# Two-layer trunk: retention, forget-gated softmax attention and gated feed-forwards

A Trainium2 kernel in Tile, and a series of changes to it. Each change is traced through the code, then its result is given.

The kernel runs two layers over 512 tokens of width 1024, kept transposed in eight `xs` tiles: a gated feed-forward, a mixer with four retention heads and eight softmax heads, and a second feed-forward. Operands are split into float32r high and low parts, and TensorE builds most products from three matmuls accumulated in PSUM. `ffn_group` computes the feed-forward input product with a seven-product block scheme, whose weight tiles move through tags that `next_places` rotates. ScalarE evaluates activations and high parts, VectorE most low parts and combinations, GpSimd powers, accumulating loads and some low parts. Tiles of one tag share a fixed number of slots, a tile waits for a slot at its first write, and generated semaphores order the engines by the tiles they read and write.

## The inputs

The reference program's inputs, by name, type and shape:

~~~text
x: float32 [1, 512, 1024]
norm_ffn1: float32 [2, 1024]
w_ffn1_in: float32 [2, 1024, 5632]
w_ffn1_out: float32 [2, 2816, 1024]
norm_mix: float32 [2, 1024]
w_in: float32 [2, 1024, 5640]
b_forget: float32 [2, 8]
ret_norm: float32 [2, 512]
w_o_ret: float32 [2, 512, 1024]
w_o_fox: float32 [2, 512, 1024]
w_out: float32 [2, 1024, 1024]
norm_ffn2: float32 [2, 1024]
w_ffn2_in: float32 [2, 1024, 5632]
w_ffn2_out: float32 [2, 2816, 1024]
norm_final: float32 [1024]
~~~

## The kernel

This version passes the check below.

~~~python
from contextlib import ExitStack
import concourse.bass as bass
from concourse import mybir
from concourse._compat import with_exitstack
F32 = mybir.dt.float32
FR = mybir.dt.float32r
AF = mybir.ActivationFunctionType
ALU = mybir.AluOpType
AX = mybir.AxisListType
PSUM = bass.MemoryType.PSUM
DRAM = bass.MemoryType.DRAM
P = 128
T = 512
D = 1024
KD = D // P
TB = T // P
DEPTH = 2
DFF = 2816
NFF = DFF // P
FF_PARTS = (((0, 4), (4, 4)), ((8, 4), (12, 4)), ((16, 2), (18, 4)))
FF_FIRST = (((2, 4),), ((6, 4), (10, 4)), ((14, 4), (18, 4)))
FF_PAIRED = (((0, 4), (4, 2)), ((6, 4), (10, 4)), ((14, 4), (18, 4)))
RH = 4
FH = 8
FD = 64
EPS = 1e-6
NEG = -1e30
C_RQ, C_RK, C_RV, C_RG = 0, 512, 1024, 1536
C_FQ, C_FK, C_FV, C_FF = 2048, 2560, 3072, 3584
C_GR, C_GF = 3592, 4616
SLOTS = {
    "x": 8, "g": 6, "r": 3, "a": 8, "p": 3, "t": 5,
}
PAIRS = {"xh": 8, "v": 4, "o": 4, "y": 4, "qk": 4}
WB = 3
@with_exitstack
def trunk(
    ctx: ExitStack,
    tc,
    x,
    norm_ffn1,
    w_ffn1_in,
    w_ffn1_out,
    norm_mix,
    w_in,
    b_forget,
    ret_norm,
    w_o_ret,
    w_o_fox,
    w_out,
    norm_ffn2,
    w_ffn2_in,
    w_ffn2_out,
    norm_final,
    c_cos,
    c_sin,
    c_decay,
    c_mask,
    c_ident,
    out,
):
    nc = tc.nc
    V, S, G, PE = nc.vector, nc.scalar, nc.gpsimd, nc.tensor
    const = ctx.enter_context(tc.tile_pool(name="const", bufs=1))
    wp = ctx.enter_context(tc.tile_pool(name="wp", bufs=1))
    sp = ctx.enter_context(tc.tile_pool(name="sp", bufs=1))
    tp = ctx.enter_context(tc.tile_pool(name="tp", bufs=2))
    dp = ctx.enter_context(tc.tile_pool(name="dp", bufs=2, space=DRAM))
    ps = ctx.enter_context(tc.tile_pool(name="ps", bufs=1, space=PSUM))
    def st(tag, name, dt=F32):
        return sp.tile([P, T], dt, tag=tag, bufs=SLOTS[tag], name=name)
    def st2(tag, name, dt=FR):
        return sp.tile([P, 2 * T], dt, tag=tag, bufs=PAIRS[tag], name=name)
    def hl(tag, name):
        t = st2(tag, name)
        return t[:, 0:T], t[:, T:2 * T]
    def wide(name, dt=F32):
        return sp.tile([P, 10 * P], dt, tag="wide", bufs=3, name=name)
    def small(shape, name, dt=F32, bufs=2):
        return tp.tile(shape, dt, tag=name, bufs=bufs, name=name)
    def pst(tag, bufs, name):
        return ps.tile([P, T], F32, tag=tag, bufs=bufs, name=name)
    def acc(name, other=False):
        return pst("lg", 2, name) if other else pst("acc", 3, name)
    def load(dst, src):
        nc.sync.dma_start(dst, src)
    ident = const.tile([P, P], F32, name="ident")
    load(ident, c_ident)
    NV = 6 * KD + DEPTH * 4
    gcol = const.tile([P, P], F32, name="gcol")
    ncol = const.tile([P, P], F32, name="ncol")
    ones = const.tile([P, 1], F32, name="ones")
    G.memset(ones, 1.0)
    mhalf = const.tile([P, TB], F32, name="mhalf")
    G.memset(mhalf, -0.5)
    mask = const.tile([P, P], F32, name="mask")
    def gain(n, l, m):
        c = (n * DEPTH + l) * KD + m
        return gcol[:, c:c + 1]
    def ngain(n, l, m):
        c = (n * DEPTH + l) * KD + m
        return ncol[:, c:c + 1]
    def rgain(l, h):
        c = 6 * KD + l * 4 + h
        return gcol[:, c:c + 1]
    def gains(a, b, parts):
        gvec = st("t", "gvec")[:, 0:P]
        G.memset(gvec, 0.0)
        for r, v in parts:
            v = v.rearrange("l (m p) -> (l m) p", p=P)
            load(gvec[r:r + v.shape[0]], v)
        o = pst("pt", 2, "gT")
        PE.transpose(o[:, 0:P], gvec, ident)
        V.tensor_copy(gcol[:, a:b], o[:, a:b])
        V.tensor_scalar(
            out=ncol[:, a:b], in0=o[:, a:b], scalar1=-1.0, scalar2=None, op0=ALU.mult
        )
    def rest_of_constants():
        gains(DEPTH * KD, NV, (
            (DEPTH * KD, norm_mix), (2 * DEPTH * KD, norm_ffn2), (6 * KD, ret_norm),
        ))
        load(mask, c_mask)
    xs = [st("x", f"x{m}") for m in range(KD)]
    xH, xL = [None] * KD, [None] * KD
    sqa = [None, None]
    def split(src, hi, lo, lo_eng=None):
        S.copy(hi, src)
        (lo_eng or V).tensor_tensor(out=lo, in0=src, in1=hi.bitcast(F32), op=ALU.subtract)
    def rows(w, r0, r1, c0, c1):
        return w[r0:r1, c0:c1].rearrange("(k p) c -> p k c", p=P)
    def halves(nm, dims, idx):
        n = dims[0] * dims[1]
        res = []
        for i, a in enumerate(idx):
            h = wp.tile([P, 1024], FR, tag="wH", bufs=WB, name=f"wH_{nm}{i}")
            lo = wp.tile([P, 1024], FR, tag="wL", bufs=WB, name=f"wL_{nm}{i}")
            h3, l3 = (
                x[:, 0:n].rearrange("p (k c) -> p k c", k=dims[0]) for x in (h, lo)
            )
            split(a, h3, l3)
            res.append((h3, l3))
        return res
    def staged(nm, parts, nk, nc_):
        w = wp.tile([P, 2048], F32, tag="wst", bufs=2, name=f"wst_{nm}")
        w = w[:, 0:nk * nc_].rearrange("p (k c) -> p k c", k=nk)
        for ks, cs, src in parts:
            load(w[:, ks, cs], src)
        return w
    ALL = slice(None)
    last_mm = [None]
    def pair(nm, parts, nk=KD):
        w = staged(nm, parts, nk, 2 * P)
        return halves(nm, (nk, P), [w[:, :, j * P:(j + 1) * P] for j in range(2)])
    def cols2(w, c, r0=0, r1=D):
        return [(ALL, ALL, rows(w, r0, r1, c, c + 2 * P))]
    def mm3(o, wh, wl, mh, ml, first, last):
        PE.matmul(o, wh, mh, start=first, stop=False)
        PE.matmul(o, wh, ml, start=False, stop=False)
        PE.matmul(o, wl, mh, start=False, stop=last)
    def proj(o, w, mvH, mvL, k0=0, nk=KD, first=True, last=True):
        h, lo = w
        for k in range(nk):
            mm3(
                o, h[:, k0 + k], lo[:, k0 + k], mvH[k], mvL[k],
                first and k == 0, last and k == nk - 1,
            )
    def proj_tok(o, b, w, k0, nk, last_k, mvH, mvL):
        h, lo = w
        bs = slice(b * P, (b + 1) * P)
        for k in range(nk):
            kk = k0 + k
            PE.matmul(o, mvH[kk][:, bs], h[:, k], start=kk == 0, stop=False)
            PE.matmul(o, mvH[kk][:, bs], lo[:, k], start=False, stop=False)
            last_mm[0] = PE.matmul(
                o, mvL[kk][:, bs], h[:, k], start=False, stop=kk == last_k
            ).ins
    def square(src, i):
        sq = st("r" if i < 2 else "t", "sq")
        S.activation(sq, src, AF.Square)
        if i < 2:
            sqa[i] = sq
        else:
            G.dma_start(sqa[i % 2], sq, accum_op=ALU.add)
        if i == KD - 1:
            V.tensor_tensor(out=sqa[0], in0=sqa[0], in1=sqa[1], op=ALU.add)
    def prep(n, l, m):
        g = gain(n, l, m)
        src = xs[m]
        xH[m], xL[m] = hl("xh", f"xh{m}")
        S.activation(xH[m], src, AF.Copy, scale=g)
        V.scalar_tensor_tensor(
            out=xL[m], in0=src, scalar=g, in1=xH[m].bitcast(F32),
            op0=ALU.mult, op1=ALU.subtract,
        )
        square(src, m)
    forms = {}
    FORM_TAGS = ("y",) * 2 + ("xh",) * 8 + ("o",) * 4
    FIRST_TAGS = ("y",) * 2 + ("o",) * 4 + ("v",) * 4 + ("qk",) * 4
    tags = [None]
    def scaled(h, lo, src, g):
        S.activation(h, src, AF.Copy, scale=g)
        V.scalar_tensor_tensor(
            out=lo, in0=src, scalar=g, in1=h.bitcast(F32), op0=ALU.mult, op1=ALU.subtract
        )
    def prep_forms(n, l, k):
        prep_blocks(n, l, k)
        prep_sums(n, l, k)
        square(xs[k], 2 * k)
        square(xs[k + 4], 2 * k + 1)
    def prep_blocks(n, l, k, first=False):
        if k == 0:
            tags[0] = iter(FIRST_TAGS if first else FORM_TAGS)
            forms.clear()
        x1, x2 = xs[k], xs[k + 4]
        H2 = T // 2
        b2 = st2(next(tags[0]), f"b2_{k}")
        scaled(b2[:, 0:T], b2[:, T:2 * T], x2, gain(n, l, k + 4))
        if k % 2 == 0:
            forms["n1", k // 2] = st2(next(tags[0]), f"n1_{k}")
        n1 = forms["n1", k // 2][:, (k % 2) * T:(k % 2 + 1) * T]
        scaled(n1[:, 0:H2], n1[:, H2:T], x1[:, 0:H2], ngain(n, l, k))
        for q in range(2):
            def at(t, c):
                return t[:, c + q * P:c + (q + 1) * P]
            forms["b21", k, q] = at(b2, 0), at(b2, T)
            forms["b22", k, q] = at(b2, H2), at(b2, T + H2)
            forms["n11", k, q] = at(n1, 0), at(n1, H2)
    def prep_sums(n, l, k):
        x1, x2 = xs[k], xs[k + 4]
        H2 = T // 2
        b1 = st("t", "b1")
        S.activation(b1, x1, AF.Copy, scale=gain(n, l, k))
        mt = wide("mt")[:, 0:2 * T]
        m1, m2, m3, m4 = (mt[:, i * H2:(i + 1) * H2] for i in range(4))
        V.tensor_tensor(out=m1, in0=b1[:, 0:H2], in1=b1[:, H2:T], op=ALU.subtract)
        V.scalar_tensor_tensor(
            out=m2, in0=x2[:, H2:T], scalar=gain(n, l, k + 4), in1=m1, op0=ALU.mult, op1=ALU.add
        )
        V.scalar_tensor_tensor(
            out=m3, in0=x2[:, H2:T], scalar=ngain(n, l, k + 4), in1=b1[:, H2:T],
            op0=ALU.mult, op1=ALU.add,
        )
        V.scalar_tensor_tensor(
            out=m4, in0=x2[:, 0:H2], scalar=gain(n, l, k + 4), in1=m2,
            op0=ALU.mult, op1=ALU.subtract,
        )
        mh, ml = st2(next(tags[0]), f"mh{k}"), st2(next(tags[0]), f"ml{k}")
        split(mt, mh, ml)
        for q in range(2):
            def at(t, c):
                return t[:, c + q * P:c + (q + 1) * P]
            for i in range(4):
                forms[f"m{i + 1}", k, q] = at(mh, i * H2), at(ml, i * H2)
    def to_dram(cols, n, nm):
        o = pst("pt", 2, f"{nm}T")
        PE.transpose(o[0:n, 0:P], cols, ident)
        sb = small([P, P], "rowsT")
        V.tensor_copy(sb[0:n], o[0:n, 0:P])
        d = dp.tile([n, P], F32, tag=f"d{n}", name=f"{nm}_d")
        load(d, sb[0:n])
        return d
    def bcast(row, tag, nm):
        t = st(tag, nm)
        load(t, row.to_broadcast([P, T]))
        return t
    def flat(d):
        return d.rearrange("(o b) t -> o (b t)", o=1)
    def rstd(src, count, nm, tag="pt", bufs=2):
        o = pst(tag, bufs, f"{nm}s")
        for b in range(TB):
            PE.matmul(o[:, b:b + 1], src[:, b * P:(b + 1) * P], ones, start=True, stop=True)
        return rpow(o[:, 0:TB], count, nm)
    def rpow(sums, count, nm):
        n = sums.shape[1]
        ms, r = small([P, n], f"ms{nm}"), small([P, n], f"rs{nm}")
        V.tensor_scalar(
            out=ms, in0=sums, scalar1=1.0 / count, scalar2=EPS, op0=ALU.mult, op1=ALU.add
        )
        G.tensor_tensor(out=r, in0=ms, in1=mhalf[:, 0:n], op=ALU.pow)
        return r
    def stats():
        rtok = rstd(sqa[0], D, "x")
        return rtok, bcast(flat(to_dram(rtok, TB, "r")), "r", "R")
    U_TAGS = ("g",) * 3 + ("p",) + ("a",) * 4
    places = {}
    def new_places(tags):
        places.update(zip(("A12", "A11", "S1", "S3", "A22", "free"), ("wst", "wst") + tags))
    def next_places():
        p = dict(places)
        places.update({
            "A12": p["free"], "A11": p["S1"], "S1": p["S3"], "S3": p["A11"], "A22": p["A12"],
            "free": p["A22"],
        })
    def wtile(w, i):
        tag = w if i % 4 else "y"
        pool, bufs = (wp, WB) if i % 4 else (sp, PAIRS["y"])
        return pool.tile([P, 1024], FR, tag=tag, bufs=bufs, name=f"{w}_{i}")
    ring = [0]
    def ffn_group(w, f, n, todo, rtok, aside):
        cw = n * P
        nk = 1024 // cw
        nh = 4 // nk
        ca, cb = f * P, DFF + f * P
        def v3(t):
            return t.rearrange("p (k c) -> p k c", k=nk)
        def place(nm, tag=None):
            tag = tag or places[nm]
            nm = f"{nm}_{f}"
            if tag == "wst":
                t = wp.tile([P, 2048], F32, tag="wst", bufs=2, name=f"wst_{nm}")
                return [t[:, s * 1024:(s + 1) * 1024] for s in range(nh)]
            if tag == "a":
                return [st("a", f"{nm}_{s}") for s in range(2 * nh)]
            return [st2(tag, f"{nm}_{s}", F32) for s in range(nh)]
        def piece(ts, r, c, s):
            n = 4 // len(ts)
            return (
                ts[s].rearrange("p (k c) -> p k c", k=n),
                rows(w, r + s * n * P, r + (s + 1) * n * P, c, c + cw),
            )
        def plain(ts, r, c):
            for s, t in enumerate(ts):
                load(*piece(ts, r, c, s))
            return ts
        def summed(ts, r0, c0, r1, c1):
            for s, t in enumerate(ts):
                load(*piece(ts, r0, c0, s))
                G.dma_start(*piece(ts, r1, c1, s), accum_op=ALU.add)
            return ts
        K2 = 4 * P
        raw = {}
        raw["A12"] = plain(place("A12"), K2, ca)
        raw["A11"] = plain(place("A11"), 0, ca)
        raw["S1"] = summed(place("S1", aside), 0, cb, K2, cb)
        raw["S3"] = summed(place("S3", aside), 0, ca, 0, cb)
        raw["A22"] = plain(place("A22"), K2, cb)
        next_places()
        def weights(nm):
            res = []
            for s in range(nh):
                h, lo = wtile("wH", ring[0]), wtile("wL", ring[0])
                ring[0] += 1
                ts = raw[nm]
                n = len(ts) // nh
                for i in range(n):
                    c = slice(i * 1024 // n, (i + 1) * 1024 // n)
                    split(ts[s * n + i], h[:, c], lo[:, c])
                res.append((v3(h), v3(lo)))
            return res
        def mm(*args, **kw):
            last_mm[0] = PE.matmul(*args, skip_group_check=True, **kw).ins
        def step(nm, form, banks, first):
            wh = weights(nm)
            for q in range(2):
                o = banks[q][:, 0:cw]
                for k in range(4):
                    h, lo = (x[:, k % nk] for x in wh[k // nk])
                    sh, sl = forms[form, k, q]
                    mm(o, sh, h, start=first and k == 0, stop=False)
                    mm(o, sh, lo, start=False, stop=False)
                    mm(o, sl, h, start=False, stop=k == 3)
        def more(nm, by, out):
            n = max(len(raw[nm]), len(raw[by]))
            def bit(ts, s):
                m = n // len(ts)
                z = ts[0].shape[1] // m
                return ts[s // m][:, s % m * z:(s % m + 1) * z]
            for s in range(n):
                V.tensor_tensor(
                    out=bit(raw[out], s), in0=bit(raw[nm], s), in1=bit(raw[by], s), op=ALU.add
                )
            raw[nm + by] = raw[out]
        def halves_of(t):
            return [t[:, q * T:q * T + cw] for q in range(2)]
        Y = [acc("Y0"), pst("po", 1, "Y1")]
        step("A12", "b21", Y, True)
        X = [acc("X0"), acc("X1")]
        step("A11", "n11", X, True)
        for go in todo[0:1]:
            go()
        c1 = halves_of(wide("c1"))
        for q in range(2):
            S.copy(c1[q], X[q][:, 0:cw])
            V.tensor_tensor(out=c1[q], in0=Y[q][:, 0:cw], in1=c1[q], op=ALU.subtract)
        more("S1", "A11", "A11")
        step("S1A11", "m2", X, False)
        for go in todo[1:]:
            go()
        d = halves_of(wide("d"))
        for q in range(2):
            S.copy(d[q], X[q][:, 0:cw])
        with tc.issue_after(last_mm[0]):
            r = rtok()
        W = [acc("W0", True), acc("W1", True)]
        step("S1", "m1", W, True)
        for q in range(2):
            S.activation(c1[q], c1[q], AF.Silu, scale=r[:, q:q + 1])
        step("S3", "m3", X, False)
        e = [st("t", f"e{q}")[:, 0:cw] for q in range(2)]
        for q in range(2):
            S.copy(e[q], X[q][:, 0:cw])
            V.tensor_tensor(out=e[q], in0=e[q], in1=W[q][:, 0:cw], op=ALU.subtract)
        more("S1A11", "A12", "A12")
        step("S1A11A12", "b22", W, False)
        for q in range(2):
            V.tensor_tensor(out=d[q], in0=W[q][:, 0:cw], in1=d[q], op=ALU.subtract)
            S.activation(d[q], d[q], AF.Silu, scale=r[:, 2 + q:3 + q])
            V.scalar_tensor_tensor(
                out=d[q], in0=e[q], scalar=r[:, 2 + q:3 + q], in1=d[q],
                op0=ALU.mult, op1=ALU.mult,
            )
        step("A22", "m4", X, False)
        for q in range(2):
            V.scalar_tensor_tensor(
                out=c1[q], in0=X[q][:, 0:cw], scalar=r[:, q:q + 1], in1=c1[q],
                op0=ALU.mult, op1=ALU.mult,
            )
        return [c1[0], c1[1], d[0], d[1]]
    def turned(ub, j, u):
        o = pst("pt", 2, "uT")
        for b in range(TB):
            PE.transpose(o[:, b * P:(b + 1) * P], ub[b][:, j * P:(j + 1) * P], ident)
        tag = U_TAGS[len(u)]
        h, lo = st(tag, "uH", FR), st(tag, "uL", FR)
        split(o, h, lo)
        u.append((h, lo))
    def ffn_in(rtok, w, groups, aside, u):
        todo = []
        ring[0] = 0
        for i, (f, n) in enumerate(groups):
            ub = ffn_group(w, f, n, todo, rtok, aside if i == 0 else None)
            todo = [
                lambda ub=ub, js=js: [turned(ub, j, u) for j in js]
                for js in (range(0, n // 2), range(n // 2, n))
            ]
        return todo
    def ffn_plain(w, mk):
        u, sil = [], []
        cha = mk(w, 0)
        chb = mk(w, DFF, True)
        for k in range(4):
            prep_blocks(0, 0, k, True)
        for k in range(2):
            prep_sums(0, 0, k)
        rtok = rpow(sums(), D, "x")
        R = bcast(flat(to_dram(rtok, TB, "r")), "r", "R")
        for jj in range(2):
            o = acc("pa")
            proj(o, cha[jj], xH, xL)
            t = st("t", "t1")
            V.tensor_tensor(out=t, in0=o, in1=R, op=ALU.mult)
            s = st("p", "sil")
            S.activation(s, t, AF.Silu)
            sil.append(s)
        for jj in range(2):
            o = acc("pb", True)
            proj(o, chb[jj], xH, xL)
            t = st("t", "t2")
            V.tensor_tensor(out=t, in0=o, in1=R, op=ALU.mult)
            V.tensor_tensor(out=t, in0=t, in1=sil[jj], op=ALU.mult)
            h, lo = st(U_TAGS[jj], "uH", FR), st(U_TAGS[jj], "uL", FR)
            split(t, h, lo)
            u.append((h, lo))
        for k in range(2, 4):
            prep_sums(0, 0, k)
        return u, rtok
    def lazy(make):
        got = []
        def get():
            if not got:
                got.append(make())
            return got[0]
        return get
    def ffn(l, which, w_i, w_o, done, paired, first=None):
        rtok = lazy(lambda: rstd(sqa[0], D, "x"))
        parts = FF_FIRST if first else FF_PAIRED if paired else FF_PARTS
        new_places(("xh",) * 4 if first else ("v", "v", "qk", "qk"))
        for pi, groups in enumerate(parts):
            last = pi == len(parts) - 1
            u = []
            if first and pi == 0:
                u, rt = ffn_plain(w_i[l], first)
                rtok = lambda: rt
            todo = ffn_in(
                rtok, w_i[l], groups, "a" if pi == 0 and (first or which == 2) else None, u
            )
            if first and pi == 0:
                rest_of_constants()
            f1 = groups[-1][0] + groups[-1][1]
            f0 = 0 if pi == 0 else groups[0][0]
            nf = f1 - f0
            n0 = nf - groups[-1][1]
            for mi in range(KD // 2):
                ms = (mi, mi + 4) if last and paired else (2 * mi, 2 * mi + 1)
                os_ = [acc("po", mi % 2 == 1) for _ in range(2)]
                r0 = f0 * P
                wt = staged(f"o{which}{l}_{f0}_{mi}", [], nf, 2 * P)
                if ms[1] == ms[0] + 1:
                    load(wt, rows(w_o[l], r0, r0 + nf * P, ms[0] * P, (ms[1] + 1) * P))
                else:
                    for jj in range(2):
                        c = slice(jj * P, (jj + 1) * P)
                        load(wt[:, :, c], rows(w_o[l], r0, r0 + nf * P, ms[jj] * P, (ms[jj] + 1) * P))
                for k0, k1 in ((0, n0), (n0, nf)):
                    nk = k1 - k0
                    h, lo = (
                        wp.tile([P, 1024], FR, tag=t, bufs=WB, name=f"{t}_o")[:, 0:nk * 2 * P]
                        .rearrange("p (k c) -> p k c", k=nk) for t in ("wH", "wL")
                    )
                    split(wt[:, k0:k1], h, lo)
                    if mi == 0:
                        for go in todo[0 if k0 == 0 else 1:1 if k0 == 0 else 2]:
                            go()
                    for jj in range(2):
                        c = slice(jj * P, (jj + 1) * P)
                        if mi == 0 and k0:
                            assert len(u) == nf
                        proj(
                            os_[jj], (h[:, :, c], lo[:, :, c]),
                            [x[0] for x in u[k0:k1]], [x[1] for x in u[k0:k1]],
                            nk=nk, first=k0 == 0, last=k1 == nf,
                        )
                for jj in range(2):
                    m = ms[jj]
                    V.scalar_tensor_tensor(
                        out=xs[m], in0=os_[jj], scalar=0.5, in1=xs[m],
                        op0=ALU.mult, op1=ALU.add,
                    )
                    if last and not paired:
                        done(m)
                if last and paired:
                    done(mi)
    def ffn_last(l, w_i, w_o):
        rtok = lazy(lambda: rstd(sqa[0], D, "x"))
        new_places(("v", "v", "qk", "qk"))
        xt = [[None, None] for _ in range(TB)]
        gf = []
        def turn():
            for n in range(2):
                for b in range(TB):
                    xt[b][n] = st("x" if n else "r" if b < 3 else "p", f"xt{b}{n}")
                    o = pst("pt", 2, "xtp")
                    for m in range(4):
                        PE.transpose(
                            o[:, m * P:(m + 1) * P], xs[n * 4 + m][:, b * P:(b + 1) * P], ident
                        )
                    S.copy(xt[b][n], o)
            for n in range(2):
                g = st("x", f"gf{n}")
                load(
                    g, norm_final[n * T:(n + 1) * T].rearrange("(o d) -> o d", o=1).to_broadcast([P, T])
                )
                gf.append(g)
        def add(b, n, o, c0=0, c1=T):
            xv = xt[b][n][:, c0:c1]
            V.scalar_tensor_tensor(
                out=xv, in0=o, scalar=0.5, in1=xv, op0=ALU.mult, op1=ALU.add
            )
            return xv
        ss = [small([P, 4], f"ss{b}", bufs=1) for b in range(TB)]
        def added(b, n, o, c0=0, c1=T, col=0):
            xv = add(b, n, o[:, 0:c1 - c0], c0, c1)
            sq = st("a", "sqf")
            S.activation(sq[:, c0:c1], xv, AF.Square, accum_out=ss[b][:, col:col + 1])
            eng = G if b < TB - 1 else V
            eng.tensor_tensor(out=xv, in0=xv, in1=gf[n][:, c0:c1], op=ALU.mult)
        def finish(b, cols):
            s1 = small([P, 1], "s1")
            V.tensor_reduce(out=s1, in_=ss[b][:, 0:cols], op=ALU.add, axis=AX.X)
            r1 = rpow(s1, D, "f")
            for n in range(2):
                if n == 0:
                    S.activation(xt[b][n], xt[b][n], AF.Copy, scale=r1)
                else:
                    V.tensor_scalar(
                        out=xt[b][n], in0=xt[b][n], scalar1=r1, scalar2=None, op0=ALU.mult
                    )
                load(out[0, b * P:(b + 1) * P, n * T:(n + 1) * T], xt[b][n])
        def units(f0, nf, n):
            for k0 in range(0, nf, 4):
                nk = min(4, nf - k0)
                r0 = (f0 + k0) * P
                w = staged(
                    f"ol_{f0}_{n}_{k0}",
                    [(ALL, ALL, rows(w_o[l], r0, r0 + nk * P, n * T, (n + 1) * T))], nk, T,
                )
                for i in range(0, nk, 2):
                    h, lo = (
                        wtile(t, ring[0]).rearrange("p (k c) -> p k c", k=2) for t in ("wH", "wL")
                    )
                    ring[0] += 1
                    split(w[:, i:i + 2], h, lo)
                    yield k0 + i, h, lo
        for pi, groups in enumerate(FF_PARTS):
            last = pi == len(FF_PARTS) - 1
            u = []
            todo = ffn_in(rtok, w_i[l], groups, None if pi else "a", u)
            f0, nf = groups[0][0], sum(n for _, n in groups)
            def product(o, b, unit, c0=0, c1=T):
                k, h, lo = unit
                bs = slice(b * P, (b + 1) * P)
                for i in range(2):
                    uh, ul = (x[:, bs] for x in u[k + i])
                    hh, ll = h[:, i, c0:c1], lo[:, i, c0:c1]
                    PE.matmul(o, uh, hh, start=k + i == 0, stop=False)
                    PE.matmul(o, uh, ll, start=False, stop=False)
                    PE.matmul(o, ul, hh, start=False, stop=k + i == nf - 1)
            if pi == 0:
                turn()
            for n in range(2):
                if last and n == 1:
                    break
                os_ = [acc(f"po{b}", b % 2 == n) for b in range(TB)]
                for unit in units(f0, nf, n):
                    if todo:
                        todo.pop(0)()
                    for b in range(TB):
                        product(os_[b], b, unit)
                for b in range(TB):
                    if last:
                        added(b, 0, os_[b])
                    else:
                        add(b, n, os_[b])
        kept = list(units(f0, nf, 1))
        os_ = [acc(f"pz{b}", b % 2 == 1) for b in range(2)]
        for unit in kept:
            for b in range(2):
                product(os_[b], b, unit)
        for b in range(2):
            added(b, 1, os_[b], col=1)
            finish(b, 2)
        for b in range(2, TB):
            cs = ((0, T),) if b < TB - 1 else ((0, T // 2), (T // 2, T))
            for i, (c0, c1) in enumerate(cs):
                o = acc(f"pz{b}{i}", (b + i) % 2 == 1)
                for unit in kept:
                    product(o[:, 0:c1 - c0], b, unit, c0, c1)
                added(b, 1, o, c0, c1, col=1 + i)
            finish(b, 1 + len(cs))
    def mix(l):
        w = w_in[l]
        def vproj(c0, nm):
            vH, vL = [], []
            os_ = []
            def part(q):
                if q == 0:
                    os_.extend(acc(f"pv{b}", b == TB - 1) for b in range(TB))
                r0 = q * T
                n = f"{nm}{l}{q}"
                wt = staged(n, [(ALL, ALL, rows(w, r0, r0 + T, c0, c0 + T))], 4, T)
                for i, wh in enumerate(halves(n, (2, T), [wt[:, 0:2], wt[:, 2:4]])):
                    for b in range(TB):
                        proj_tok(os_[b], b, wh, q * 4 + 2 * i, 2, KD - 1, xH, xL)
                if q == 1:
                    for b in range(TB):
                        h, lo = hl("v", "v")
                        S.activation(h, os_[b], AF.Copy, scale=rtok[:, b:b + 1])
                        V.scalar_tensor_tensor(
                            out=lo, in0=os_[b], scalar=rtok[:, b:b + 1], in1=h.bitcast(F32),
                            op0=ALU.mult, op1=ALU.subtract,
                        )
                        vH.append(h)
                        vL.append(lo)
            return vH, vL, [lambda: part(0), lambda: part(1)]
        fvH, fvL, fv_units = vproj(C_FV, "fv")
        rvH, rvL, rv_units = vproj(C_RV, "rv")
        cd = dp.tile([FH, T], F32, tag="dc", name="c_d")
        def forget():
            wf = small([P, KD, FH], "wf")
            load(wf, rows(w, 0, D, C_FF, C_FF + FH))
            bf = small([FH, 1], "bf")
            load(bf, b_forget[l].rearrange("(h o) -> h o", o=1))
            ws = []
            for q in range(2):
                t = st("a", "wfs", FR)
                G.memset(t.bitcast(F32), 0.0)
                t = t.rearrange("p (k c) -> p k c", k=4)
                split(wf[:, 4 * q:4 * q + 4], t[:, :, 0:FH], t[:, :, 32:32 + FH])
                ws.append(t)
            of = pst("po", 1, "of")
            for k in range(KD):
                wk = ws[k // 4][:, k % 4]
                PE.matmul(of, wk, xH[k], start=k == 0, stop=False)
                PE.matmul(of, wk, xL[k], start=False, stop=k == KD - 1)
            z = st("t", "z")[0:FH]
            V.tensor_copy(z, of[32:32 + FH])
            V.tensor_tensor(out=z, in0=of[0:FH], in1=z, op=ALU.add)
            V.tensor_tensor(out=z, in0=z, in1=R[0:FH], op=ALU.mult)
            V.tensor_scalar(out=z, in0=z, scalar1=bf, scalar2=None, op0=ALU.add)
            lz = st("t", "lz")[0:FH]
            V.scalar_tensor_tensor(out=lz, in0=z, scalar=-1.0, in1=z, op0=ALU.mult, op1=ALU.min)
            S.activation(lz, lz, AF.Exp)
            S.activation(lz, lz, AF.Ln, bias=1.0)
            V.scalar_tensor_tensor(out=z, in0=z, scalar=0.0, in1=lz, op0=ALU.min, op1=ALU.subtract)
            one = st("a", "one")[0:FH]
            G.memset(one, 1.0)
            V.tensor_tensor_scan(lz, one, z, 0.0, ALU.mult, ALU.subtract)
            load(cd, lz)
        oH, oL = [None] * 4, [None] * 4
        qs, ks = {}, {}
        def fqk(p):
            got = []
            def fq():
                got.extend(pair(
                    f"fqk{l}{p}",
                    [(ALL, slice(0, P), rows(w, 0, D, C_FQ + p * P, C_FQ + (p + 1) * P)),
                     (ALL, slice(P, 2 * P), rows(w, 0, D, C_FK + p * P, C_FK + (p + 1) * P))],
                ))
                o = acc("pq")
                proj(o, got[0], xH, xL)
                q = st("t", "qt")
                V.scalar_tensor_tensor(
                    out=q, in0=o, scalar=FD ** -0.5, in1=R, op0=ALU.mult, op1=ALU.mult
                )
                qp = hl("qk", "q")
                for hh in range(2):
                    qq = qp[hh]
                    a, b = slice(hh * 64, hh * 64 + 64), slice(64 - hh * 64, 128 - hh * 64)
                    S.copy(qq[a], q[a])
                    G.tensor_tensor(out=qq[b], in0=q[a], in1=qq[a].bitcast(F32), op=ALU.subtract)
                    qs[2 * p + hh] = qq
            def fk():
                o = acc("pk")
                proj(o, got[1], xH, xL)
                for hh in range(2):
                    a = slice(hh * 64, hh * 64 + 64)
                    kd = st("t", f"kd{hh}")
                    for b in (slice(0, 64), slice(64, 128)):
                        V.tensor_tensor(out=kd[b], in0=o[a], in1=R[a], op=ALU.mult)
                    k1, k2 = hl("qk", f"k{hh}")
                    split(kd, k1, k2, G)
                    ks[2 * p + hh] = (k1, k2)
            return [fq, fk]
        soft, pos = {}, {}
        last_exp = []
        def probs(h, i):
            if i == 0:
                neg, diag = bcast(cd[h:h + 1], "a", f"neg{h}"), st("a", f"diag{h}")
                G.tensor_tensor(
                    out=diag.rearrange("p (b t) -> p b t", b=TB),
                    in0=neg.rearrange("p (b t) -> p b t", b=TB),
                    in1=mask.unsqueeze(1).to_broadcast([P, TB, P]), op=ALU.add,
                )
                soft[h] = (wide(f"pr{h}"), neg, diag)
            pr, neg, diag = soft[h]
            k1, k2 = ks[h]
            n = (i + 1) * P
            ts_ = slice(i * P, n)
            lg = pst("lg", 2, "lg")
            PE.matmul(lg[:, :n], qs[h][:, ts_], k1[:, :n], start=True, stop=False)
            PE.matmul(lg[:, :n], qs[h][:, ts_], k2[:, :n], start=False, stop=True)
            o0 = i * (i + 1) // 2 * P
            e = pr[:, o0:o0 + n]
            mn = small([P, 1], "mn", bufs=4)
            low = 3.0e38
            for c0, c1, add in ((0, i * P, neg), (i * P, n, diag)):
                if c1 > c0:
                    V.tensor_tensor_reduce(
                        out=e[:, c0:c1], in0=lg[:, c0:c1], in1=add[:, c0:c1], op0=ALU.add,
                        op1=ALU.min, scale=-1.0, scalar=low, accum_out=mn,
                    )
                    low = mn
            ls = small([P, 1], "ls", bufs=4)
            ins = S.activation(e, e, AF.Exp, bias=mn, scale=-1.0, accum_out=ls)
            last_exp[:] = [ins.ins]
            rl = small([P, 1], "rl", bufs=4)
            V.reciprocal(rl, ls)
            S.activation(e, e, AF.Copy, scale=rl)
        def weigh(h, j):
            p, hh = h // 2, h % 2
            pr = soft[h][0]
            n = T - j * P
            pt = pst("pt", 2, "ptr")
            for i in range(j, TB):
                o0 = (i * (i + 1) // 2 + j) * P
                PE.transpose(pt[:, (i - j) * P:(i - j + 1) * P], pr[:, o0:o0 + P], ident)
            pH, pL = st("a", "pH", FR), st("a", "pL", FR)
            split(pt[:, :n], pH[:, :n], pL[:, :n])
            if j == 0:
                pos[h] = pst("po", 1, "po")
            po = pos[h]
            vs = slice(p * P, (p + 1) * P)
            mm3(
                po[:, j * P:], fvH[j][:, vs], fvL[j][:, vs], pH[:, :n], pL[:, :n],
                j == 0, j == TB - 1,
            )
            if j == TB - 1:
                if hh == 0:
                    oH[p], oL[p] = hl("o", "o")
                r = slice(hh * 64, hh * 64 + 64)
                split(po[r], oH[p][r], oL[p][r])
        gates = {}
        def gated(o, tag, nm):
            t = st(tag, nm)
            V.tensor_tensor(out=t, in0=o, in1=R, op=ALU.mult)
            return t
        def gate(gi, m0):
            got = []
            def one(jj):
                if jj == 0:
                    c0 = (C_GR, C_GF)[gi]
                    got.extend(pair(f"g{l}{gi}{m0}", cols2(w, c0 + m0 * P)))
                o = acc("pg")
                proj(o, got[jj], xH, xL)
                gates[gi, m0 + jj] = gated(o, "g", "gt")
            return [lambda: one(0), lambda: one(1)]
        rot = []
        rqks = {}
        sgs = {}
        yH, yL = [None] * RH, [None] * RH
        def rqk(h):
            got = []
            def one(n):
                if not rot:
                    for nm, src in (("CR", c_cos), ("SR", c_sin)):
                        t = st("r", nm)
                        load(t, src)
                        G.tensor_tensor(out=t, in0=t, in1=R, op=ALU.mult)
                        rot.append(t)
                CR, SR = rot
                if n == 0:
                    got.extend(pair(
                        f"rqk{l}{h}",
                        [(ALL, slice(0, P), rows(w, 0, D, C_RQ + h * P, C_RQ + (h + 1) * P)),
                         (ALL, slice(P, 2 * P), rows(w, 0, D, C_RK + h * P, C_RK + (h + 1) * P))],
                    ))
                o = acc("prq")
                proj(o, got[n], xH, xL)
                a, bb = st("t", "ra"), st("t", "rb")
                V.tensor_tensor(out=a, in0=o, in1=CR, op=ALU.mult)
                V.tensor_tensor(out=bb[0:64], in0=o[64:128], in1=SR[64:128], op=ALU.mult)
                V.tensor_tensor(out=bb[64:128], in0=o[0:64], in1=SR[0:64], op=ALU.mult)
                G.tensor_tensor(out=a, in0=a, in1=bb, op=ALU.add)
                hi, lo = hl("qk", "rq")
                split(a, hi, lo, G)
                rqks[h, n] = (hi, lo)
            return [lambda: one(0), lambda: one(1)]
        def rgate(h0):
            got = []
            def one(jj):
                if jj == 0:
                    got.extend(pair(f"rg{l}{h0}", cols2(w, C_RG + h0 * P)))
                o = acc("prg")
                proj(o, got[jj], xH, xL)
                sgs[h0 + jj] = gated(o, "g", "sg")
            return [lambda: one(0), lambda: one(1)]
        decs = {}
        def retain(h):
            env = {}
            def score(j):
                if j == 0:
                    for hn in (h, h + 1):
                        if hn < RH and hn not in decs:
                            decs[hn] = st("a", "dec")
                            load(decs[hn], c_decay[:, hn])
                    env["ro"] = pst("po", 1, "ro")
                (qH, qL), (kH, kL) = rqks[h, 0], rqks[h, 1]
                js = slice(j * P, (j + 1) * P)
                n = T - j * P
                sc = pst("lg", 2, "sc")
                mm3(sc[:, :n], kH[:, js], kL[:, js], qH[:, j * P:], qL[:, j * P:], True, True)
                s = st("a", "s")
                V.tensor_tensor(out=s[:, :n], in0=sc[:, :n], in1=decs[h][:, :n], op=ALU.mult)
                sH, sL = st("a", "sH", FR), st("a", "sL", FR)
                split(s[:, :n], sH[:, :n], sL[:, :n], G)
                es = slice(h * P, (h + 1) * P)
                mm3(
                    env["ro"][:, j * P:], rvH[j][:, es], rvL[j][:, es], sH[:, :n], sL[:, :n],
                    j == 0, j == TB - 1,
                )
            def post():
                osb = st("p", "osb")
                S.copy(osb, env["ro"])
                sq = st("p", "rsq")
                S.activation(sq, osb, AF.Square)
                rb = bcast(flat(to_dram(rstd(sq, P, "h", "pt", 2), TB, "rr")), "p", "rb")
                V.scalar_tensor_tensor(
                    out=osb, in0=osb, scalar=rgain(l, h), in1=rb, op0=ALU.mult, op1=ALU.mult
                )
                sg = sgs[h]
                S.activation(sg, sg, AF.Silu)
                G.tensor_tensor(out=osb, in0=osb, in1=sg, op=ALU.mult)
                yH[h], yL[h] = hl("y", "y")
                split(osb, yH[h], yL[h], G)
            return [lambda j=j: score(j) for j in range(TB)] + [post]
        def interleave(main, fill):
            done = 0
            for i, f in enumerate(main):
                f()
                upto = (i + 1) * len(fill) // len(main)
                while done < upto:
                    fill[done]()
                    done += 1
        def step(h):
            res = []
            for i in range(TB):
                if h < FH:
                    res.append(lambda i=i: probs(h, i))
                if h > 0:
                    res.append(lambda i=i: weigh(h - 1, i))
            return res
        rv_units[0]()
        with tc.issue_after(last_mm[0]):
            rtok = rstd(sqa[0], D, "x")
            R = bcast(flat(to_dram(rtok, TB, "r")), "r", "R")
        for f in rv_units[1:] + rqk(0):
            f()
        interleave(retain(0), rqk(1) + rgate(0))
        forget()
        interleave(retain(1), rqk(2) + rgate(2))
        interleave(retain(2), rqk(3))
        interleave(retain(3), fv_units)
        for f in fqk(0):
            f()
        interleave(step(0) + step(1), fqk(1))
        interleave(step(2) + step(3), fqk(2) + gate(0, 0))
        interleave(step(4) + step(5), fqk(3) + gate(1, 0))
        interleave(step(6) + step(7) + step(8), gate(0, 2))
        mH, mL = [], []
        def m_pair(m):
            return hl("v" if m < 4 else "qk", f"m{m}")
        for m in range(0, KD, 2):
            for gi in range(2):
                if (gi, m) not in gates:
                    for f in gate(gi, m):
                        f()
            ch = pair(
                f"wo{l}{m}",
                [(slice(0, 4), ALL, rows(w_o_ret[l], 0, 4 * P, m * P, (m + 2) * P)),
                 (slice(4, 8), ALL, rows(w_o_fox[l], 0, 4 * P, m * P, (m + 2) * P))],
            )
            for jj in range(2):
                g0, g1 = gates[0, m + jj], gates[1, m + jj]
                with tc.issue_after(last_exp[0]):
                    S.activation(g0, g0, AF.Sigmoid)
                    S.activation(g1, g1, AF.Sigmoid)
                o2 = acc("pyr", True)
                proj(o2, ch[jj], yH, yL, nk=4)
                V.tensor_tensor(out=g0, in0=o2, in1=g0, op=ALU.mult)
                o1 = acc("pyf", True)
                proj(o1, ch[jj], oH, oL, k0=4, nk=4)
                V.tensor_tensor(out=g1, in0=o1, in1=g1, op=ALU.mult)
                G.tensor_tensor(out=g0, in0=g0, in1=g1, op=ALU.add)
                hi, lo = m_pair(m + jj)
                split(g0, hi, lo, G)
                mH.append(hi)
                mL.append(lo)
        for k in range(KD // 2):
            ch = pair(f"wo2{l}{k}", [
                (ALL, slice(jj * P, (jj + 1) * P),
                 rows(w_out[l], 0, D, (k + 4 * jj) * P, (k + 4 * jj + 1) * P))
                for jj in range(2)
            ])
            for jj in range(2):
                m = k + 4 * jj
                o = acc("pw", k % 2 == 1)
                proj(o, ch[jj], mH, mL)
                V.tensor_tensor(out=xs[m], in0=o, in1=xs[m], op=ALU.add)
            prep_forms(2, l, k)
    ssx = const.tile([P, 2 * TB], F32, name="ssx")
    def sums():
        o = small([P, TB], "sumx")
        V.tensor_tensor(out=o, in0=ssx[:, 0:TB], in1=ssx[:, TB:2 * TB], op=ALU.add)
        return o
    def first_pair(w, c0, aside=False):
        n = 2 if aside else 4
        if aside:
            ts = [st("a", "w0").rearrange("p (k c) -> p k c", k=n) for _ in range(4)]
        else:
            t = wp.tile([P, 2048], F32, tag="wst", bufs=2, name="wst_first")
            t = t.rearrange("p (k c) -> p k c", k=KD)
            ts = [t[:, k:k + n] for k in range(0, KD, n)]
        for i, t in enumerate(ts):
            load(t, rows(w, i * n * P, (i + 1) * n * P, c0, c0 + 2 * P))
        res = []
        for jj in range(2):
            res.append([
                wp.tile([P, 1024], FR, tag=tag, bufs=WB, name=f"{tag}_first")
                .rearrange("p (k c) -> p k c", k=KD) for tag in ("wH", "wL")
            ])
        for jj in range(2):
            for i, t in enumerate(ts):
                split(
                    t[:, :, jj * P:(jj + 1) * P],
                    *(x[:, i * n:(i + 1) * n] for x in res[jj]),
                )
        return res
    def inputs():
        for hf in range(2):
            xi = []
            for b in range(TB):
                t = st("g", "xi")
                load(t, x[0, b * P:(b + 1) * P, hf * T:(hf + 1) * T])
                xi.append(t)
            if hf == 0:
                gains(0, DEPTH * KD, ((0, norm_ffn1),))
            for m in range(hf * 4, hf * 4 + 4):
                o = pst("pt", 2, "xT") if m % 2 else pst("lg", 2, "xT")
                for b in range(TB):
                    PE.transpose(o[:, b * P:(b + 1) * P], xi[b][:, (m % 4) * P:(m % 4 + 1) * P], ident)
                if m % 2:
                    S.copy(xs[m], o)
                else:
                    V.tensor_copy(xs[m], o)
                xH[m], xL[m] = hl("xh", f"xh{m}")
                scaled(xH[m], xL[m], xs[m], gain(0, 0, m))
            for b in range(TB):
                sq = st("r", "sq")
                c = hf * TB + b
                S.activation(sq, xi[b], AF.Square, accum_out=ssx[:, c:c + 1])
    inputs()
    for l in range(DEPTH):
        ffn(l, 1, w_ffn1_in, w_ffn1_out, lambda m: prep(1, l, m), False, None if l else first_pair)
        mix(l)
        if l + 1 < DEPTH:
            ffn(l, 2, w_ffn2_in, w_ffn2_out, lambda k: prep_forms(0, l + 1, k), True)
        else:
            ffn_last(l, w_ffn2_in, w_ffn2_out)
def _tables():
    import numpy as np
    f = np.float32
    half = P // 2
    inv = np.power(f(10000.0), -np.arange(0, P, 2, dtype=f) / f(P)).astype(f)
    ang = (np.arange(T, dtype=f)[:, None] * inv[None, :]).astype(f)
    cos, sin = np.cos(ang).astype(f).T, np.sin(ang).astype(f).T
    c_cos = np.concatenate([cos, cos], 0)
    c_sin = np.concatenate([sin, -sin], 0)
    lg = np.log1p(-np.exp2(-5.0 - np.arange(RH)))
    diff = np.arange(T)[None, :] - np.arange(P)[:, None]
    dec = np.where(diff >= 0, np.exp(lg[:, None, None] * np.maximum(diff, 0)), 0.0) * P ** -0.5
    i = np.arange(P)
    return {
        "c_cos": np.ascontiguousarray(c_cos, dtype=f),
        "c_sin": np.ascontiguousarray(c_sin, dtype=f),
        "c_decay": np.ascontiguousarray(dec.transpose(1, 0, 2), dtype=f),
        "c_mask": np.where(i[None, :] <= i[:, None], 0.0, NEG).astype(f),
        "c_ident": np.eye(P, dtype=f),
    }
_INS = [
    "x", "norm_ffn1", "w_ffn1_in", "w_ffn1_out", "norm_mix", "w_in", "b_forget", "ret_norm",
    "w_o_ret", "w_o_fox", "w_out", "norm_ffn2", "w_ffn2_in", "w_ffn2_out", "norm_final",
]
_CONSTS = ["c_cos", "c_sin", "c_decay", "c_mask", "c_ident"]
def kernel(**inputs):
    import numpy as np
    import concourse.bacc as bacc
    import concourse.tile as tile
    from concourse.bass_utils import run_bass_kernel_spmd
    nc = bacc.Bacc(
        "TRN2", target_bir_lowering=False, num_devices=1, dynamic_dma_scratch_size=2048
    )
    tables = _tables()
    arrays, args = {}, []
    for name in _INS + _CONSTS:
        a = np.ascontiguousarray(inputs[name] if name in inputs else tables[name])
        arrays[f"in_{name}"] = a
        args.append(
            nc.dram_tensor(f"in_{name}", a.shape, mybir.dt.from_np(a.dtype), kind="ExternalInput").ap()
        )
    o = nc.dram_tensor("out_0", (1, T, D), F32, kind="ExternalOutput").ap()
    with tile.TileContext(nc, schedule_with_timeline_sim=True) as tc:
        trunk(tc, *args, o)
    r = run_bass_kernel_spmd(nc, [arrays], core_ids=[0])
    return r.results[0]["out_0"]
~~~

## The check

Each version is built for the chip and then run in the instruction-level simulator with its race detector on. The run must end, and the outputs must be finite and agree with the reference within bounds. A version can fail by a data race (a PSUM bank conflict among them), a semaphore race, a deadlock, NaN or inf, wrong values, a read of memory that it has not written, or a refusal by the build. The simulator fills memory that was never written with NaN and refuses most reads of bytes that still belong to an earlier tile. Tile gives a tile its slot at its first write; tiles of one tag take their slots in the order in which the code first writes them, while other ready work may be reordered; a deadlock over slots is found when the kernel is built.

## Change 1, to the kernel above

~~~diff
--- before.py
+++ after.py
@@ -195,7 +195,7 @@
         square(src, m)
     forms = {}
     FORM_TAGS = ("y",) * 2 + ("xh",) * 8 + ("o",) * 4
-    FIRST_TAGS = ("y",) * 2 + ("o",) * 4 + ("v",) * 4 + ("qk",) * 4
+    FIRST_TAGS = ("o",) * 4 + ("v",) * 4
     tags = [None]
     def scaled(h, lo, src, g):
         S.activation(h, src, AF.Copy, scale=g)
@@ -207,24 +207,28 @@
         prep_sums(n, l, k)
         square(xs[k], 2 * k)
         square(xs[k + 4], 2 * k + 1)
-    def prep_blocks(n, l, k, first=False):
+    def blocks(k, b1, b2):
+        H2 = T // 2
+        for q in range(2):
+            for nm, b, c in (("b11", b1, 0), ("b21", b2, 0), ("b22", b2, H2)):
+                forms[nm, k, q] = tuple(t[:, c + q * P:c + (q + 1) * P] for t in b)
+    def first_blocks():
+        tags[0] = iter(FIRST_TAGS)
+        for k in range(4):
+            blocks(k, (xH[k], xL[k]), (xH[k + 4], xL[k + 4]))
+    def prep_blocks(n, l, k):
         if k == 0:
-            tags[0] = iter(FIRST_TAGS if first else FORM_TAGS)
+            tags[0] = iter(FORM_TAGS)
             forms.clear()
         x1, x2 = xs[k], xs[k + 4]
         H2 = T // 2
         b2 = st2(next(tags[0]), f"b2_{k}")
         scaled(b2[:, 0:T], b2[:, T:2 * T], x2, gain(n, l, k + 4))
         if k % 2 == 0:
-            forms["n1", k // 2] = st2(next(tags[0]), f"n1_{k}")
-        n1 = forms["n1", k // 2][:, (k % 2) * T:(k % 2 + 1) * T]
-        scaled(n1[:, 0:H2], n1[:, H2:T], x1[:, 0:H2], ngain(n, l, k))
-        for q in range(2):
-            def at(t, c):
-                return t[:, c + q * P:c + (q + 1) * P]
-            forms["b21", k, q] = at(b2, 0), at(b2, T)
-            forms["b22", k, q] = at(b2, H2), at(b2, T + H2)
-            forms["n11", k, q] = at(n1, 0), at(n1, H2)
+            forms["b1", k // 2] = st2(next(tags[0]), f"b1_{k}")
+        b1 = forms["b1", k // 2][:, (k % 2) * T:(k % 2 + 1) * T]
+        scaled(b1[:, 0:H2], b1[:, H2:T], x1[:, 0:H2], gain(n, l, k))
+        blocks(k, (b1[:, 0:H2], b1[:, H2:T]), (b2[:, 0:T], b2[:, T:2 * T]))
     def prep_sums(n, l, k):
         x1, x2 = xs[k], xs[k + 4]
         H2 = T // 2
@@ -233,17 +237,14 @@
         mt = wide("mt")[:, 0:2 * T]
         m1, m2, m3, m4 = (mt[:, i * H2:(i + 1) * H2] for i in range(4))
         V.tensor_tensor(out=m1, in0=b1[:, 0:H2], in1=b1[:, H2:T], op=ALU.subtract)
-        V.scalar_tensor_tensor(
-            out=m2, in0=x2[:, H2:T], scalar=gain(n, l, k + 4), in1=m1, op0=ALU.mult, op1=ALU.add
-        )
-        V.scalar_tensor_tensor(
-            out=m3, in0=x2[:, H2:T], scalar=ngain(n, l, k + 4), in1=b1[:, H2:T],
-            op0=ALU.mult, op1=ALU.add,
-        )
-        V.scalar_tensor_tensor(
-            out=m4, in0=x2[:, 0:H2], scalar=gain(n, l, k + 4), in1=m2,
-            op0=ALU.mult, op1=ALU.subtract,
-        )
+        for o, a, g, b in (
+            (m2, x2[:, H2:T], ngain(n, l, k + 4), m1),
+            (m3, x2[:, H2:T], gain(n, l, k + 4), b1[:, H2:T]),
+            (m4, x2[:, 0:H2], ngain(n, l, k + 4), m2),
+        ):
+            V.scalar_tensor_tensor(
+                out=o, in0=a, scalar=g, in1=b, op0=ALU.mult, op1=ALU.subtract
+            )
         mh, ml = st2(next(tags[0]), f"mh{k}"), st2(next(tags[0]), f"ml{k}")
         split(mt, mh, ml)
         for q in range(2):
@@ -375,13 +376,13 @@
         Y = [acc("Y0"), pst("po", 1, "Y1")]
         step("A12", "b21", Y, True)
         X = [acc("X0"), acc("X1")]
-        step("A11", "n11", X, True)
+        step("A11", "b11", X, True)
         for go in todo[0:1]:
             go()
         c1 = halves_of(wide("c1"))
         for q in range(2):
             S.copy(c1[q], X[q][:, 0:cw])
-            V.tensor_tensor(out=c1[q], in0=Y[q][:, 0:cw], in1=c1[q], op=ALU.subtract)
+            V.tensor_tensor(out=c1[q], in0=Y[q][:, 0:cw], in1=c1[q], op=ALU.add)
         more("S1", "A11", "A11")
         step("S1A11", "m2", X, False)
         for go in todo[1:]:
@@ -438,8 +439,7 @@
         u, sil = [], []
         cha = mk(w, 0)
         chb = mk(w, DFF, True)
-        for k in range(4):
-            prep_blocks(0, 0, k, True)
+        first_blocks()
         for k in range(2):
             prep_sums(0, 0, k)
         rtok = rpow(sums(), D, "x")
@@ -457,7 +457,9 @@
             proj(o, chb[jj], xH, xL)
             t = st("t", "t2")
             V.tensor_tensor(out=t, in0=o, in1=R, op=ALU.mult)
-            V.tensor_tensor(out=t, in0=t, in1=sil[jj], op=ALU.mult)
+            V.scalar_tensor_tensor(
+                out=t, in0=t, scalar=-1.0, in1=sil[jj], op0=ALU.mult, op1=ALU.mult
+            )
             h, lo = st(U_TAGS[jj], "uH", FR), st(U_TAGS[jj], "uL", FR)
             split(t, h, lo)
             u.append((h, lo))
@@ -474,7 +476,7 @@
     def ffn(l, which, w_i, w_o, done, paired, first=None):
         rtok = lazy(lambda: rstd(sqa[0], D, "x"))
         parts = FF_FIRST if first else FF_PAIRED if paired else FF_PARTS
-        new_places(("xh",) * 4 if first else ("v", "v", "qk", "qk"))
+        new_places(("qk",) * 4 if first else ("v", "v", "qk", "qk"))
         for pi, groups in enumerate(parts):
             last = pi == len(parts) - 1
             u = []
@@ -523,7 +525,7 @@
                 for jj in range(2):
                     m = ms[jj]
                     V.scalar_tensor_tensor(
-                        out=xs[m], in0=os_[jj], scalar=0.5, in1=xs[m],
+                        out=xs[m], in0=os_[jj], scalar=-0.5, in1=xs[m],
                         op0=ALU.mult, op1=ALU.add,
                     )
                     if last and not paired:
@@ -554,7 +556,7 @@
         def add(b, n, o, c0=0, c1=T):
             xv = xt[b][n][:, c0:c1]
             V.scalar_tensor_tensor(
-                out=xv, in0=o, scalar=0.5, in1=xv, op0=ALU.mult, op1=ALU.add
+                out=xv, in0=o, scalar=-0.5, in1=xv, op0=ALU.mult, op1=ALU.add
             )
             return xv
         ss = [small([P, 4], f"ss{b}", bufs=1) for b in range(TB)]
~~~

The change reuses `xH` and `xL` as the first feed-forward's block forms, flips signs in the seven-product scheme and residual adds, and moves that call's weight places to `qk`. Two things are to be checked: whether `d` and `e` in `ffn_group` combine `X` and `W` with signs matching the new forms, and whether four `qk` slots hold all `qk` weight tiles a group keeps live together.

The diff negates `m2`, `m3`, `m4` and the first-row form but keeps `m1` and `b22`, so `X` changes sign and `W` does not. `c1` is switched to `ALU.add`, yet `e[q]` is still `X` minus `W` and `d[q]` still `W` minus the saved `X`. Both would have to be sums, so the values are wrong. That fault needs a run, and slots are settled earlier, at build.

`new_places` puts `S1`, `S3`, `A22` and `free` on `qk`. The group with f = 2 loads `S1` and `S3` into `a`, and `next_places()` then moves `A12` and `A11` to `qk` beside `S1`. The group with f = 6 has `nh` = 2, so these three ask for six tiles from `"qk": 4`.

`A12` and `A11` are written first and fill four slots; the load of `S1` waits. `A11` is still needed by `more("S1", "A11", "A11")`, which reads `S1`, and `A12` by `more("S1A11", "A12", "A12")`, which reads that sum. No slot is freed until `S1` is loaded, and `S1` has no slot: the circle is closed.

Verdict: it deadlocks.

Result: the version deadlocked.

~~~text
DeadlockException: Deadlock detected!
Tile S1_6_0_980 (needed by I-982, InstDMACopy from kernel.py::86) is waiting for a slot of tag 'qk' of pool 'sp' (bufs=4); all of that tag's slots are held by A11_6_0_976, A11_6_1_977, A12_6_0_972, A12_6_1_973.
Tile wst_S1_10_1260 (needed by I-1261, InstDMACopy from kernel.py::86) is waiting for a slot of tag 'wst' of pool 'wp' (bufs=2); all of that tag's slots are held by wst_A22_6_991, wst_S3_6_986.
If the tiles on a line above must be live at the same time, raise bufs= for their tag or give some of them another tag.
  line 1063, in kernel: with tile.TileContext(nc, schedule_with_timeline_sim=True) as tc:
~~~

## Change 2, to the kernel above

This one passes the check and is taken as given; a later change starts from it.

~~~diff
--- before.py
+++ after.py
@@ -639,7 +639,7 @@
             finish(b, 1 + len(cs))
     def mix(l):
         w = w_in[l]
-        def vproj(c0, nm):
+        def vproj(c0, nm, stacked=False):
             vH, vL = [], []
             os_ = []
             def part(q):
~~~

## Change 3, to the kernel above

~~~diff
--- before.py
+++ after.py
@@ -31,7 +31,7 @@
 SLOTS = {
     "x": 8, "g": 6, "r": 3, "a": 8, "p": 3, "t": 5,
 }
-PAIRS = {"xh": 8, "v": 4, "o": 4, "y": 4, "qk": 4}
+PAIRS = {"xh": 4, "xg": 4, "v": 4, "o": 4, "y": 4, "qk": 4}
 WB = 3
 @with_exitstack
 def trunk(
@@ -186,7 +186,7 @@
     def prep(n, l, m):
         g = gain(n, l, m)
         src = xs[m]
-        xH[m], xL[m] = hl("xh", f"xh{m}")
+        xH[m], xL[m] = hl("xh" if m < 4 else "xg", f"xh{m}")
         S.activation(xH[m], src, AF.Copy, scale=g)
         V.scalar_tensor_tensor(
             out=xL[m], in0=src, scalar=g, in1=xH[m].bitcast(F32),
@@ -194,8 +194,8 @@
         )
         square(src, m)
     forms = {}
-    FORM_TAGS = ("y",) * 2 + ("xh",) * 8 + ("o",) * 4
-    FIRST_TAGS = ("y",) * 2 + ("o",) * 4 + ("v",) * 4 + ("qk",) * 4
+    FORM_TAGS = ("y",) * 2 + ("xh",) * 4 + ("xg",) * 4 + ("o",) * 4
+    FIRST_TAGS = ("y",) * 2 + ("o",) * 4 + ("v",) * 4
     tags = [None]
     def scaled(h, lo, src, g):
         S.activation(h, src, AF.Copy, scale=g)
@@ -213,8 +213,12 @@
             forms.clear()
         x1, x2 = xs[k], xs[k + 4]
         H2 = T // 2
-        b2 = st2(next(tags[0]), f"b2_{k}")
-        scaled(b2[:, 0:T], b2[:, T:2 * T], x2, gain(n, l, k + 4))
+        if first:
+            b2 = xH[k + 4], xL[k + 4]
+        else:
+            t = st2(next(tags[0]), f"b2_{k}")
+            b2 = t[:, 0:T], t[:, T:2 * T]
+            scaled(b2[0], b2[1], x2, gain(n, l, k + 4))
         if k % 2 == 0:
             forms["n1", k // 2] = st2(next(tags[0]), f"n1_{k}")
         n1 = forms["n1", k // 2][:, (k % 2) * T:(k % 2 + 1) * T]
@@ -222,8 +226,8 @@
         for q in range(2):
             def at(t, c):
                 return t[:, c + q * P:c + (q + 1) * P]
-            forms["b21", k, q] = at(b2, 0), at(b2, T)
-            forms["b22", k, q] = at(b2, H2), at(b2, T + H2)
+            forms["b21", k, q] = tuple(at(t, 0) for t in b2)
+            forms["b22", k, q] = tuple(at(t, H2) for t in b2)
             forms["n11", k, q] = at(n1, 0), at(n1, H2)
     def prep_sums(n, l, k):
         x1, x2 = xs[k], xs[k + 4]
@@ -474,7 +478,7 @@
     def ffn(l, which, w_i, w_o, done, paired, first=None):
         rtok = lazy(lambda: rstd(sqa[0], D, "x"))
         parts = FF_FIRST if first else FF_PAIRED if paired else FF_PARTS
-        new_places(("xh",) * 4 if first else ("v", "v", "qk", "qk"))
+        new_places(("qk", "qk", "xh", "xh") if first else ("v", "v", "qk", "qk"))
         for pi, groups in enumerate(parts):
             last = pi == len(parts) - 1
             u = []
@@ -1002,7 +1006,7 @@
                     S.copy(xs[m], o)
                 else:
                     V.tensor_copy(xs[m], o)
-                xH[m], xL[m] = hl("xh", f"xh{m}")
+                xH[m], xL[m] = hl("xh" if m < 4 else "xg", f"xh{m}")
                 scaled(xH[m], xL[m], xs[m], gain(0, 0, m))
             for b in range(TB):
                 sq = st("r", "sq")
~~~

The change splits tag `xh` into `xh` and `xg`, lets the first feed-forward read `xH[k + 4]` and `xL[k + 4]` as its `b2` forms, and moves weight places. Two things are to be checked: whether four slots each of `xh` and `qk` hold every weight tile `ffn_group` keeps live together, and whether the `xg` tiles keep their contents until the last step reading `b21` or `b22`.

With `n` = 4 a place on `qk` or `xh` costs two tiles. The group with f = 2 loads `S1` and `S3` into `a` and `A22` into `xh`, once `ffn_plain`'s `proj` calls have released the four `xh` tiles. Rotation then gives f = 6 `A12` on `xh`, `A11` and `S1` on `qk`; f = 10 `A12` and `A22` on `xh`, `A11` and `S3` on `qk`; f = 14 `A22` on `xh`, `S1` and `S3` on `qk`; f = 18 the same as f = 6. The rest is on `wst`. The ten first forms use exactly `y`, `o` and `v`. No group needs more than four slots of either tag, and for these slots a later group waits only for earlier work.

`inputs` fills the four `xg` slots for `m` = 4 to 7 with `gain(0, 0, m)`, the scale `b2` had. Residual adds change `xs`, not these tiles. The next `xg` write is `prep` with `m` = 4 in the last part; it waits until the f = 18 group's `step("S1A11A12", "b22", W, False)` has released the old tile, and that step needs nothing from `prep`.

Verdict: it passes the check.

Result: the version passed the check.

## Change 4, on top of change 2

~~~diff
--- before.py
+++ after.py
@@ -654,6 +654,16 @@
                 if q == 1:
                     for b in range(TB):
                         h, lo = hl("v", "v")
+                        if stacked:
+                            for g, t in enumerate((h, lo)):
+                                t = t.rearrange("p (h s d) -> p h s d", h=4, s=2)
+                                scaled(
+                                    t[:, :, 0], t[:, :, 1],
+                                    os_[b][:, g * 256:(g + 1) * 256]
+                                    .rearrange("p (h d) -> p h d", h=4), rtok[:, b:b + 1],
+                                )
+                            vH.append((h, lo))
+                            continue
                         S.activation(h, os_[b], AF.Copy, scale=rtok[:, b:b + 1])
                         V.scalar_tensor_tensor(
                             out=lo, in0=os_[b], scalar=rtok[:, b:b + 1], in1=h.bitcast(F32),
@@ -662,7 +672,7 @@
                         vH.append(h)
                         vL.append(lo)
             return vH, vL, [lambda: part(0), lambda: part(1)]
-        fvH, fvL, fv_units = vproj(C_FV, "fv")
+        fvS, _, fv_units = vproj(C_FV, "fv", True)
         rvH, rvL, rv_units = vproj(C_RV, "rv")
         cd = dp.tile([FH, T], F32, tag="dc", name="c_d")
         def forget():
@@ -731,10 +741,12 @@
                     split(kd, k1, k2, G)
                     ks[2 * p + hh] = (k1, k2)
             return [fq, fk]
-        soft, pos = {}, {}
+        soft, pos, sums_of, osbs = {}, {}, {}, {}
         last_exp = []
         def probs(h, i):
             if i == 0:
+                if h % 2 == 0:
+                    sums_of[h // 2] = small([P, 2 * TB], "ls")
                 neg, diag = bcast(cd[h:h + 1], "a", f"neg{h}"), st("a", f"diag{h}")
                 G.tensor_tensor(
                     out=diag.rearrange("p (b t) -> p b t", b=TB),
@@ -760,12 +772,25 @@
                         op1=ALU.min, scale=-1.0, scalar=low, accum_out=mn,
                     )
                     low = mn
-            ls = small([P, 1], "ls", bufs=4)
-            ins = S.activation(e, e, AF.Exp, bias=mn, scale=-1.0, accum_out=ls)
+            c = 2 * i + h % 2
+            ins = S.activation(
+                e, e, AF.Exp, bias=mn, scale=-1.0, accum_out=sums_of[h // 2][:, c:c + 1]
+            )
             last_exp[:] = [ins.ins]
-            rl = small([P, 1], "rl", bufs=4)
-            V.reciprocal(rl, ls)
-            S.activation(e, e, AF.Copy, scale=rl)
+        def normed(p):
+            rl = small([P, 2 * TB], "rl")
+            V.reciprocal(rl, sums_of[p])
+            rw = st("p", "rw")
+            V.tensor_copy(
+                rw.rearrange("p (c d) -> p c d", d=FD), rl.unsqueeze(2).to_broadcast([P, 2 * TB, FD])
+            )
+            rb = pst("pt", 2, "rlT")
+            for i in range(TB):
+                PE.transpose(rb[:, i * P:(i + 1) * P], rw[:, i * P:(i + 1) * P], ident)
+            osb = osbs[p]
+            V.tensor_tensor(out=osb, in0=rb, in1=osb, op=ALU.mult)
+            oH[p], oL[p] = hl("o", "o")
+            split(osb, oH[p], oL[p])
         def weigh(h, j):
             p, hh = h // 2, h % 2
             pr = soft[h][0]
@@ -779,16 +804,18 @@
             if j == 0:
                 pos[h] = pst("po", 1, "po")
             po = pos[h]
-            vs = slice(p * P, (p + 1) * P)
-            mm3(
-                po[:, j * P:], fvH[j][:, vs], fvL[j][:, vs], pH[:, :n], pL[:, :n],
-                j == 0, j == TB - 1,
-            )
+            v = fvS[j][h // 4][:, (h % 4) * P:(h % 4 + 1) * P]
+            PE.matmul(po[:, j * P:], v, pH[:, :n], start=j == 0, stop=False)
+            PE.matmul(po[:, j * P:], v, pL[:, :n], start=False, stop=j == TB - 1)
             if j == TB - 1:
                 if hh == 0:
-                    oH[p], oL[p] = hl("o", "o")
+                    osbs[p] = st("p", "osum")
                 r = slice(hh * 64, hh * 64 + 64)
-                split(po[r], oH[p][r], oL[p][r])
+                o = osbs[p][r]
+                S.copy(o, po[64 - hh * 64:128 - hh * 64])
+                V.tensor_tensor(out=o, in0=po[r], in1=o, op=ALU.add)
+                if hh == 1:
+                    normed(p)
         gates = {}
         def gated(o, tag, nm):
             t = st(tag, nm)
~~~

The change stacks each fox head's high and low value parts in one stationary operand and moves softmax normalisation from `probs` to `normed`, after the value product. Two things are to be checked: whether each `sums_of` column reaches, through `rw` and the transposes into `rb`, its own head's rows and query columns of `osb`, and whether two `ls` slots keep `sums_of[p]` intact until `normed(p)` reads it.

`probs(h, i)` accumulates into column `c = 2 * i + h % 2`, with the queries of block `i` on the partitions. `normed` repeats column c over columns 64c to 64c+63 of `rw`, so block `i` holds the even head's reciprocals in its first 64 columns and the odd head's in its last 64. The transpose turns these into rows 0–63 and 64–127 of `rb`, with queries along the columns. `weigh` fills the same rows of `osbs[p]`, adding the high-value and low-value halves of `po`, whose columns are also queries. Every reciprocal meets its own head and query, and the eight columns are written by the pair's eight `probs` calls.

`step(h)` alternates `probs(h, i)` with `weigh(h - 1, i)`. `sums_of[p + 1]` is first written in `step(2p + 2)`, and the last `weigh` of that step calls `normed(p)`: two tiles are live. `sums_of[p + 2]` comes in `step(2p + 4)`; its first write needs the slot that `V.reciprocal(rl, sums_of[p])` releases, and that read waits for nothing later. Two `ls` slots are enough.

Verdict: it passes the check.

Result: the version passed the check.
